# A change to a kernel

A Trainium2 kernel in Tile. Each change is traced through the code before it is run; then its result is given, and at the end why.

## The inputs

From the reference program:

~~~python
D_MODEL = 1024
BATCH = 1
SEQ = 256
DEPTH = 1
D_CONV = D_MODEL // 2
D_POOL = D_MODEL // 2
D_SC = D_MODEL // 2
CONV_A_K = 31
SC_K = 3
POOL_WINDOWS = (2, 4, 8, 16)
N_POOL_GROUPS = len(POOL_WINDOWS)
POOL_GROUP_DIM = D_POOL // N_POOL_GROUPS
POOL_OUT_DIM = D_MODEL // N_POOL_GROUPS
MAX_WINDOW = max(POOL_WINDOWS)
N_BRANCH = 3
PROJ_SPLITS = (D_CONV, 2 * D_CONV, 2 * D_CONV + D_POOL, 2 * D_CONV + D_POOL + D_SC,
               2 * D_CONV + D_POOL + 2 * D_SC, 2 * D_CONV + D_POOL + 3 * D_SC)
D_IN_PROJ = 2 * D_CONV + D_POOL + 3 * D_SC + N_BRANCH * D_MODEL
N_MEM = 256
XATTN_HEADS = 4
XATTN_HEAD_DIM = D_MODEL // XATTN_HEADS
MOE_GROUPS = 4
EXPERTS_PER_GROUP = 4
N_EXPERTS = MOE_GROUPS * EXPERTS_PER_GROUP
EXPERT_TOP_K = 2
D_EXPERT = D_MODEL // 4
EPS = 1e-6
GRID_W = 64
ATT_HEADS = 8
ATT_KV_HEADS = 2
ATT_HEAD_DIM = 64
ATT_Q_DIM = ATT_HEADS * ATT_HEAD_DIM
ATT_KV_DIM = ATT_KV_HEADS * ATT_HEAD_DIM
ATT_BLOCK = 128
ROPE_THETA = 10000.0
X_HEADS = 4
def setup_inputs(seed=0):
    out = dict(first_inputs(seed))
    for name, value in second_inputs(seed + 1).items():
        if name != "x":
            out[name + "_2"] = value
    return out
def setup_inputs(seed=0):
    import zlib
    import numpy as np
    out = dict(_drawn_inputs(seed))
    spreads = {}
    factors = {'pool_scale': 3.448,
     'norm_x_g': 8.0,
     'norm_mem_g': 3.503,
     'b_rg': 28.109,
     'b_re': 22.265,
     'q_norm_g_2': 8.0,
     'k_norm_g_2': 6.54,
     'conv_b_2': 3.912,
     'hg_lb_2': 2.778,
     'hg_out_norm_g_2': 3.006}
    for name, (base, spread) in spreads.items():
        noise = np.random.default_rng([zlib.crc32(name.encode()), seed]).standard_normal(out[name].shape)
        drawn = base * np.exp(spread * noise) if base else spread * noise
        out[name] = jnp.asarray(drawn.astype(out[name].dtype))
    for name, factor in factors.items():
        out[name] = (out[name] * factor).astype(out[name].dtype)
    return out
~~~

## The kernel

This version passes the check below. Parts that the changes do not touch are left out, as marked.

~~~python
import copy
from contextlib import ExitStack, contextmanager
import numpy as np
import concourse.bacc as bacc
import concourse.bass as bass
import concourse.tile as tile
from concourse import mybir
from concourse.bass_utils import run_bass_kernel_spmd
F32 = mybir.dt.float32
F32R = mybir.dt.float32r
U8 = mybir.dt.uint8
AF = mybir.ActivationFunctionType
# ... lines 13 to 15 left out
P = 128
T = 256
D = 1024
EPS = 1e-6
# ... lines 20 to 94 left out
VOFF = {}
# ... lines 96 to 103 left out
        self.dep = [None] * nk
# ... lines 105 to 110 left out
        self.flat = banks
# ... lines 112 to 117 left out
class Task:
    def __init__(self, gen, prio, ready):
        self.gen, self.prio, self.ready = gen, prio, ready
        self.pe, self.on, self.done, self.busy = False, None, False, False
    def at(self):
# ... lines 123 to 129 left out
class Clock:
# ... lines 131 to 148 left out
    def issue(self, eng, cost, reads, writes, lag=0.0):
# ... lines 150 to 157 left out
        for ap in reads:
# ... lines 159 to 164 left out
            else:
                l.append([lo, hi, end, False, eng])
# ... lines 167 to 172 left out
class Engine:
    BASE = (AF.Copy, AF.Identity, AF.Square)
# ... lines 175 to 192 left out
                    c.func = f
            c.issue(self.key, cost, reads, writes)
            return fn(out, *args, **kw)
        return call
class Net:
# ... lines 198 to 204 stand in the diff
        self.dbg = dbg or {}
        self.c = Clock()
        self.V = Engine(self.c, tc.nc.vector, "dve")
        self.S = Engine(self.c, tc.nc.scalar, "act")
        self.rings = {}
        pool = lambda name, bufs, **kw: ctx.enter_context(tc.tile_pool(name=name, bufs=bufs, **kw))
        self.cpool = pool("const", 1)
        self.stg = pool("stg", self.STG)
        self.wsp = pool("wsp", 4)
        self.big = pool("big", 8)
        self.sml = pool("sml", 3)
        self.ps = pool("ps", 8, space=PSUM)
        self.uid = 0
        self.tasks = []
        self.gowner, self.groups = [], []
# ... lines 220 to 225 stand in the diff
            self.pieces.append((name, nk, nc_, off))
            off += P * nk * nc_
        self.used = self.n_dma = self.n_hi = self.n_lo = 0
        self.stage, self.whi, self.wlo = {}, {}, {}
        self.kept = {"stg": self.stage, "whi": self.whi, "wlo": self.wlo}
# ... lines 231 to 234 left out
    def tile(self, pool, shape, dt, tag, bufs):
# ... lines 236 to 242 left out
        ring.append(name)
# ... lines 244 to 253 left out
    def v4(self, dt=F32):
        return self.t4(dt).rearrange("p (a t) -> p a t", a=4)
# ... lines 256 to 259 left out
    def t8(self, dt=F32):
        return self.tile(self.big, [P, 8, T], dt, "t8", 8)
    def t1(self, w=256):
        return self.tile(self.sml, [P, 256], F32, "t1", 4)[:, :w]
    def t2(self, tag="t2", bufs=2, pool=None):
        return self.tile(pool or self.sml, [P, 2, T], F32, tag, bufs)
    def col(self, w, tag="col", bufs=8):
        return self.tile(self.sml, [P, 16 if tag == "col" else 8], F32, tag, bufs)[:, :w]
    def row(self, tag, bufs=1, pool=None):
        return self.tile(pool or self.sml, [P, T], F32, tag, bufs)
    def vec(self, name, i, n=1):
        o, _ = VOFF[name]
        return self.vecs[:, o + i:o + i + n]
# ... lines 273 to 278 left out
    def spawn(self, gen, prio):
        t = Task(gen, prio, self.now)
        self.tasks.append(t)
        self.tasks.sort(key=lambda x: x.prio)
        return t
# ... lines 284 to 294 left out
    def runnable(self, t, late=False):
        at = t.at()
# ... lines 297 to 301 left out
    def wait(*ts):
        yield None, lambda: max(t.ready for t in ts) if all(t.done for t in ts) else None
    def splits(self, urgent):
        c, f = self.c, self.c.free
        for n, eng, lim, tag in ((self.n_lo, "dve", self.LO - 1, ("wlo", self.LO)),
# ... lines 307 to 312 left out
            at = max(c.when([src] + ([self.whi[n]] if eng == "dve" else [])), self.room(*tag))
# ... lines 314 to 323 left out
    def room(self, tag, bufs):
# ... lines 325 to 346 left out
    def cost(self, n):
        name, nk, nc, _ = self.pieces[n]
        return nk * nc / 1024 * (1.3 if name.startswith("w_e") else 2.7)
    def load(self, most=1 << 30):
        while self.n_dma < min(len(self.pieces), most):
            _, nk, nc, off = self.pieces[self.n_dma]
            w = nk * nc
            if len(self.ringed) < self.STG:
                s = self.tile(self.stg, [P, 1024], F32, "stg", self.STG)[:, :w]
# ... lines 356 to 364 left out
    def lend(self, n):
        self.lending = True
        for _ in range(n):
            t = self.t8().rearrange("p a t -> p (a t)")
            self.spare += [t[:, :1024], t[:, 1024:]]
        self.load()
    def reclaim(self):
        self.lending, self.spare = False, []
    def dma(self, eng, out, in_):
        eng.dma_start(out, in_)
        c = self.c
        at = c.when([], [out])
# ... lines 377 to 392 left out
    def need(self, t, until=None):
        while t is not None and not t.done and not (until and until()):
            if self.advance(t):
                continue
            f = self.c.free
            late = min(f["dve"], f["act"])
            at = [x.at() if x.pe else (x.at() if x is t else max(x.at(), late)) - self.AHEAD
                  for x in self.tasks if x.at() is not None]
            at = [x for x in at if x > self.now]
            if at:
                self.skip = min(at)
            else:
                x = next((x for x in [t] + self.tasks if x.at() is not None), None)
                if x is not None:
                    self.step(x)
                else:
                    self.force()
        self.skip = 0.0
# ... lines 411 to 416 left out
    def bank(self, n=1):
        def free():
            if len(self.live) + n > self.banks:
                return None
            ring, busy = self.rings.get((id(self.ps), "b"), []), self.busy()
            idle = sorted(self.c.used(x) for x in ring if x not in busy)
            k = n - 1 - (8 - len(ring))
            return 0.0 if k < 0 else idle[k] if k < len(idle) else None
        yield "pe", free
        bs = [self.bank_tile() for _ in range(n)]
        return bs[0] if n == 1 else bs
    def acquire(self, tag, n, most):
        yield None, lambda: 0.0 if self.held.get(tag, 0) + n <= most else None
        self.held[tag] = self.held.get(tag, 0) + n
# ... lines 431 to 441 left out
    def unbank(self, *bs):
        for b in bs:
            self.live.remove(b.tensor.name)
    def gtile(self):
        self.banks = self.BANKS
        room = lambda: len(self.busy()) <= 6
# ... lines 448 to 451 left out
    def gbanks(self, n):
        self.groups.append([[], None])
        bs = []
        for _ in range(n):
            bs.append(self.tile(self.ps, [P, 512], F32, "b", 8))
# ... lines 457 to 466 left out
    def take(self, name):
        nm, nk, ncol, _ = self.pieces[self.used]
# ... lines 469 to 478 left out
    def settle(self, aps, out):
        at = self.c.when(aps, out)
        while at > self.now + 0.1 and self.advance():
            pass
    def mm(self, out, lhsT, rhs, start, stop):
        n = size(rhs)
        slow = rhs.dtype == F32
        self.c.issue("pe", max(0.107 if slow else 0.027, 0.0022 + n * (4 if slow else 1) / 2400.0), [lhsT, rhs], [out])
        self.nc.tensor.matmul(out, lhsT, rhs, start=start, stop=stop, skip_group_check=True)
# ... lines 488 to 493 left out
        for _ in range(npc):
# ... lines 495 to 524 left out
        for _ in range(npc):
# ... lines 526 to 545 left out
    def split_hi(self, act, k, n, src):
        self.S.copy(act.hi[:, k:k + n], src)
    def split_lo(self, act, k, n, src):
        self.V.tensor_sub(act.lo[:, k:k + n], src, act.hi[:, k:k + n])
        act.mark(k, n)
    def split(self, *args):
        self.split_hi(*args)
        self.split_lo(*args)
# ... lines 554 to 557 left out
    def warm(self, func):
        self.S.activation(self.scrap, self.eps, func)
    def small(self, w):
        return self.col(w) if w <= 16 else self.t1(w) if w <= 256 else self.t2().rearrange("p a t -> p (a t)")[:, :w]
    def seed(self, ms, w, eps=None, out=None):
        s = self.small(w) if out is None else out
        self.S.activation(s, ms, AF.Abs_reciprocal_sqrt, bias=self.eps if eps is None else eps)
        return s
    def newton(self, out, ms, w, seed, eps=EPS):
        a = self.small(w)
        self.V.scalar_tensor_tensor(a, ms, eps, seed, op0=ALU.add, op1=ALU.mult)
        self.V.scalar_tensor_tensor(a, a, -0.5, seed, op0=ALU.mult, op1=ALU.mult)
        self.V.scalar_tensor_tensor(out, a, 1.5, seed, op0=ALU.add, op1=ALU.mult)
    def rsqrt(self, out, ms, w):
        self.newton(out, ms, w, self.seed(ms, w))
    class Sum:
        def __init__(self, net, tag="acc"):
            self.net, self.acc, self.tag, self.tiles, self.n = net, None, tag, [], 0
        def add(self, x, gain=None, keep=None):
# ... lines 577 to 598 left out
    def rms(self, tiles, r, rc=None):
# ... lines 600 to 614 left out
    def memory(self, mem, gname, act, r=None, rc=None):
        m, st = self.t8(), self.Sum(self, "macc")
# ... lines 617 to 629 left out
        act.dep = [t] * 8
        return (self.rms_task(st, t, None, rc, 2), self.rms_task(st, t, r, None, 6)) if r is not None else t
    def k_proj(self, name, act, g, kT, rt, r):
        ps = self.lin(name, act)
        def ev():
            yield from self.wait(rt)
# ... lines 636 to 639 left out
    def v_proj(self, name, act, g, v, rt, rc):
        ps = self.lin_tok(name, act)
        def ev():
            yield from self.wait(rt)
# ... lines 644 to 647 left out
    def softmax(self, ps, scale, nscale):
        nb, sm, rs = [self.col(2, "smx", 16) for _ in range(3)]
        self.V.tensor_reduce(nb, ps, axis=AX.X, op=ALU.max)
# ... lines 651 to 661 left out
    def scales(self, rt, rc, by):
        sc = [self.col(2, "scl", 4) for _ in range(2)]
        def gen():
            yield from self.wait(rt)
# ... lines 666 to 679 left out
    def xhead(self, h, q, kT, v, out, deps, vdep, sc):
        yield from self.wait(*deps)
# ... lines 682 to 733 left out
        self.ones128 = const("ones128", P, 1.0 / 128)
# ... lines 735 to 753 left out
        for _ in range(self.WARM):
# ... lines 755 to 777 left out
    def mixer(self, raw, rt, r, act, keys, values):
        V, S = self.V, self.S
# ... lines 780 to 782 left out
        def a_ev(g, ps):
            yield from self.wait(rt)
# ... lines 785 to 812 left out
        def conv_c():
            for b in range(4):
                yield from self.wait(*c_done[:b // 2 + 1])
# ... lines 816 to 825 left out
        def cb_ev(ps):
            yield from self.wait(cconv)
# ... lines 828 to 832 left out
        def gates(n=2):
# ... lines 834 to 838 left out
            for _ in range(n):
                ps = self.lin(w, act)
                sg = self.v4()
# ... lines 842 to 846 left out
        def c_out(g, ps):
            yield from self.wait(g2[g][1])
# ... lines 849 to 864 left out
        def pool_task():
            yield from self.wait(ud)
# ... lines 867 to 880 left out
        def p_out(g, ps, dep):
            yield from self.wait(g1[g][1], dep)
# ... lines 883 to 904 left out
        mact = self.new_act()
        def a_out(g, ps):
            yield from self.wait(g0[g][1], mdep[g])
# ... lines 908 to 920 left out
        self.drain(*[t for t in mact.dep[4:5]])
        return mact
    def conv_a(self, apad, done, aact):
        V, S = self.V, self.S
        acc = self.v4()
        for g in range(2):
            yield from self.wait(done[g])
            bs = (2 * g, 2 * g + 1)
# ... lines 929 to 937 left out
        aact.dep[0].prio = 0
# ... lines 939 to 946 left out
        st = self.Sum(self, "macc")
# ... lines 948 to 963 left out
    def residual(self, name, act, gname, turn=0):
        nxt = self.new_act() if gname else None
        st = self.Sum(self)
# ... lines 967 to 985 left out
    def rms_task(self, st, after, r, rc=None, prio=0):
        def gen():
            if after is not None:
                yield from self.wait(after)
# ... lines 990 to 995 left out
        V = self.V
        b4 = lambda t: t.to_broadcast([P, 2, 4])
        mx, oh, im = self.pc(1), self.pc(4), self.pc(1)
        V.tensor_reduce(mx, src, axis=AX.X, op=ALU.max)
        V.tensor_tensor(oh, src, b4(mx), op=ALU.is_ge)
        V.tensor_mul(oh, oh, self.idx4[:, None, :].to_broadcast([P, 2, 4]))
        V.tensor_reduce(im, oh, axis=AX.X, op=ALU.max)
        V.tensor_tensor(oh, oh, b4(im), op=ALU.is_equal)
        return mx, oh
    def route(self, rc, sel):
        V, S = self.V, self.S
        bank = yield from self.bank()
# ... lines 1008 to 1027 left out
        eg, sg = self.pc(4), self.pc(1)
# ... lines 1029 to 1043 left out
        V.tensor_reduce(rk, rm, axis=AX.X, op=ALU.add)
# ... lines 1045 to 1054 left out
        V.tensor_reduce(sg, eg, axis=AX.X, op=ALU.add)
        l2 = self.pc(4)
        V.scalar_tensor_tensor(l2, oh1, -3.0e38, ls, op0=ALU.mult, op1=ALU.add)
        _, oh2 = self.first_max(l2)
        V.tensor_add(oh1, oh1, oh2)
        V.tensor_mul(ex, ex, oh1)
        V.tensor_reduce(s2, ex, axis=AX.X, op=ALU.add)
# ... lines 1062 to 1067 left out
    def slot_scalars(self, out, bank, sels):
        n = len(sels)
        b = bank[:, :8 * n].rearrange("p (g e) -> p g e", g=n)[:, :, 0:5]
# ... lines 1071 to 1075 left out
    def expert_hidden(self, h, sc, e, ea):
        s = self.tile(self.ph[0], [P, T], F32, "hs", 2)
        self.S.activation(s, h[:, 0:T], AF.Silu, scale=sc[:, 0:1])
        self.V.scalar_tensor_tensor(s, h[:, T:2 * T], sc[:, 1 + e:2 + e], s, op0=ALU.mult, op1=ALU.mult)
# ... lines 1080 to 1086 left out
    def new_ea(self, bufs=4):
        return [self.tile(self.ph[0], [P, 2, P], F32R, "mea", bufs) for _ in range(2)]
# ... lines 1089 to 1101 left out
    def overflow(self, xh, xl, loads, room):
        V, S = self.V, self.S
        p = self.ph[0]
        ohg, rk = self.routed
        past = p.tile([P, 2, 1], F32, name="past")
# ... lines 1107 to 1115 stand in the diff
            s, hi, lo = st[:, turn[0]:turn[0] + 1024], hl[:, :1024], hl[:, 1024:]
            off = self.pieces[n][3]
            self.nc.sync.dma_start(s, self.a["wstream"][off:off + P * 1024].rearrange("(p w) -> p w", p=P))
            S.copy(hi, s)
            V.tensor_sub(lo, s, hi)
            return hi, lo
        for g in range(4):
            sel = p.tile([P, 2, P], F32R, tag="osel", name=self.name("osel"))
            selT = p.tile([P, T], F32R, tag="oselT", name=self.name("oselT"))
            for i in range(2):
                V.tensor_scalar(sel[:, i], self.iota, past[:, i], ohg[:, i, g:g + 1], op0=ALU.is_equal, op1=ALU.mult)
            b = bank()
# ... lines 1128 to 1131 left out
            self.slot_scalars(sc, bank(), [sel])
            sc = sc[:, 0, 0:5]
            for k in range(8):
                b = bank()[:, :P]
                self.gather(b, xh, xl, sel, k)
                self.gather_split(xg[:, 0, k], xg[:, 1, k], b, k)
            y = gt().flat
            for e in range(4):
                h, k = bank(), 0
                ups, downs = loads[4 * g + e]
                for n in ups:
                    hi, lo = load(n)
                    k = self.up_mm(h, xg[:, 0], xg[:, 1], [(hi[:, c * 512:(c + 1) * 512], lo[:, c * 512:(c + 1) * 512])
                                                           for c in range(2)], k)
                ea = self.new_ea(2)
                for _ in self.expert_hidden(h, sc, e, ea):
# ... lines 1148 to 1151 left out
            for half in range(2):
                cs = slice(half * 512, half * 512 + 512)
                S.copy(yt[:, 0, cs], y[half])
# ... lines 1155 to 1169 left out
        self.S.activation(hi, ps, AF.Copy, scale=g)
        self.V.scalar_tensor_tensor(lo, ps, g, hi, op0=ALU.mult, op1=ALU.subtract)
    def moe(self, st, xdone, fill):
        V, S = self.V, self.S
        p = self.ph[0]
        rc = self.col(2, "rc", 2)
        rt = self.rms_task(st, xdone[1], None, rc)
# ... lines 1177 to 1180 left out
        def xtok():
            for half in range(2):
                yield from self.wait(xdone[half])
# ... lines 1184 to 1193 left out
        def routing():
            yield from self.wait(rt)
            yield from self.route(rc, sel)
        xt, ro = self.spawn(xtok(), 1), self.spawn(routing(), 0)
        selT = p.tile([P, 4, T], F32R, name="selT")
        xgh, xgl = [p.tile([P, 8, 4 * P], F32R, name=n) for n in ("xgh", "xgl")]
        def scalars():
            yield from self.wait(ro)
            b = yield from self.bank()
            self.slot_scalars(sc, b, [sel[:, :, g] for g in range(4)])
            self.unbank(b)
        def selt():
            yield from self.wait(ro)
            for j in range(2):
                b = yield from self.bank()
# ... lines 1209 to 1214 left out
                self.unbank(b)
        def gathers(k):
            yield from self.wait(ro, xt)
            b = yield from self.bank()
# ... lines 1219 to 1221 left out
            self.unbank(b)
        gd = [self.spawn(gathers(k), 1) for k in range(8)]
        sct, sT = self.spawn(scalars(), 2), self.spawn(selt(), 3)
        self.warm(AF.Exp)
        fill()
        self.drain(ro, xt, *gd, sct, sT)
        while self.tasks:
            self.need(self.tasks[0])
        of = lambda nm, e: [i for i, x in enumerate(PLAN) if x[:2] == (nm, e)]
        loads = [(of("w_e_gu", e), of("w_e_down", e)) for e in range(16)]
# ... lines 1232 to 1238 stand in the diff
                self.overflow(xh, xl, loads, room)
        self.c.__dict__.update(clock)
        self.lend(self.LEND)
        with self.phase("moe1"):
            return self.experts(xgh, xgl, sc, selT)
    def experts(self, xgh, xgl, sc, selT):
        V, S = self.V, self.S
        self.warm(AF.Silu)
        dn = [self.bank_now().rearrange("p (a t) -> p a t", a=2) for _ in range(4)]
        def hidden(e):
# ... lines 1249 to 1251 left out
            for _ in range(4):
# ... lines 1253 to 1257 left out
            t = self.groups[-1][1] = self.spawn(self.expert_hidden(h, sc[:, g], e % 4, ea), 0)
            return ea, t
        def combine(g, y, after):
            yt = self.t8(F32R).rearrange("p a t -> p (a t)").rearrange("p (c d) -> p c d", c=2)
            for j in range(2):
                cs = slice(j * 512, j * 512 + 512)
                S.copy(yt[:, 0, cs], y[j])
                V.tensor_sub(yt[:, 1, cs], y[j], yt[:, 0, cs])
                yield
            for m in range(8):
                if m % 4 == 0:
                    yield "pe", lambda: 0.0 if after is None else after.ready if after.done else None
                for c in range(2):
                    self.mm(dn[m // 2][:, m % 2], yt[:, c, m * P:(m + 1) * P], selT[:, g],
# ... lines 1272 to 1274 left out
        for e in range(16):
            (ea, t), nxt = nxt, hidden(e + 1) if e < 15 else None
            if e == self.BACK:
# ... lines 1278 to 1293 left out
    def block1(self):
# ... lines 1295 to 1300 left out
        raw, act, st, r = self.new_act(), self.new_act(), self.Sum(self), self.row("r", 2)
# ... lines 1302 to 1308 left out
        def start():
            yield from self.wait(rt)
            late = None
            for k in range(0, 8, 2):
                h = self.t2()
                for i in range(2):
                    self.V.scalar_tensor_tensor(h[:, i], x[:, k + i], self.vec("norm_mix_g", k + i), r,
                                                op0=ALU.mult, op1=ALU.mult)
                self.split_hi(act, k, 2, h)
                if late:
                    self.split_lo(*late)
                late = act, k, 2, h
                yield
            self.split_lo(*late)
        pt = self.spawn(parts(), 1)
        raw.dep = [pt] * 8
        rt = self.rms_task(st, pt, r, None, 1)
        act.dep = [self.spawn(start(), 1)] * 8
        rm, rmc = self.row("rm"), self.col(2, "rmc", 1)
        vd, kd, mt, tl = [], [], [], []
        def keys(load):
            if load:
                tl.append(self.new_act())
# ... lines 1332 to 1334 left out
            self.spawn(self.router_gain(), 9)
            tl.extend((self.t8(), self.t8().rearrange("p a t -> p (a t)").rearrange("p (i d) -> p i d", i=2)))
            for g in range(2):
                kd.append(self.k_proj("w_xkv", tl[0], g, tl[1], mt[1], rm))
        def values():
            vd.append(self.v_proj("w_xkv", tl[0], len(vd), tl[2], mt[0], rmc))
        with self.phase("mix", t4=8, pad=2, padw=286):
            mact = self.mixer(raw, rt, r, act, keys, values)
        act, st, xd = self.residual("w_o", mact, "norm_x_g", 4)
        rc = self.col(2, "rc", 2)
        rt = self.rms_task(st, xd[1], None, rc)
        self.show("x1", x)
        with self.phase("xattn", t4=2):
            o = self.xattn("w_xq", act, rt, rc, tl[1], tl[2], kd, vd, values)
            self.drain(*o.dep)
        mem2 = self.new_act()
        self.rm2, self.rmc2 = self.row("rm"), self.col(2, "rmc", 1)
        self.mt2 = self.memory(self.a["memT_2"], "mem_norm_g_2", mem2, self.rm2, self.rmc2)
        _, st, xd = self.residual("w_xo", o, None)
# ... lines 1354 to 1359 stand in the diff
        return dn
    def between(self, dn):
        V, x = self.V, self.x
        gg = self.cpool.tile([P, 8], F32, name="gg")
        V.tensor_mul(gg, self.vec("norm_f_g", 0, 8), self.vec("pre_mix_g_2", 0, 8))
        act = self.new_act()
        st, sg = self.Sum(self), self.Sum(self, "macc")
        r, rc, rf = self.row("r", 2), self.col(2, "rc", 2), self.row("rl")
        def first():
# ... lines 1369 to 1375 left out
            for j in range(4):
                k = 2 * j
                st.add(x[:, k:k + 2])
                sg.add(x[:, k:k + 2], lambda i: self.vec("norm_f_g", k + i))
                yield
            self.warm(AF.Abs_reciprocal_sqrt)
            b, c = bs = yield from self.bank(2)
            self.mean_bc(b[:, :T], st.acc, self.ones1024)
            self.mean_bc(c[:, :T], sg.acc, self.ones1024)
            yield
            def mix(o, w):
                m = self.small(w)
                V.tensor_scalar(m, b[:, o:o + w], EPS, None, op0=ALU.mult)
                V.tensor_add(m, m, c[:, o:o + w])
                return m, self.seed(m, w, self.eps2)
            m, s = mix(0, T)
            self.mean_col(b[:, T:T + 2], st.acc)
            self.mean_col(c[:, T:T + 2], sg.acc)
            self.newton(r, m, T, s, EPS * EPS)
            self.seed(b[:, :T], T, out=rf)
            both.extend((mix(T, 2), bs))
        both = []
        def second():
            yield from self.wait(t)
            (m, s), bs = both
            self.newton(rc, m, 2, s, EPS * EPS)
            yield
            self.newton(rf, bs[0][:, :T], T, rf)
            self.unbank(*bs)
        def scale():
            yield from self.wait(t2)
            for k in range(8):
                V.scalar_tensor_tensor(x[:, k], x[:, k], self.vec("norm_f_g", k), rf, op0=ALU.mult, op1=ALU.mult)
                yield
# ... lines 1410 to 1416 stand in the diff
        flat = lambda t: t.rearrange("p a t -> p (a t)")
        lbv = self.vec("hg_lb_2", 0, 16).rearrange("p (d l b) -> p d l b", d=2, l=2)
        mx = self.col(8).rearrange("p (d b) -> p d b", d=2)
        e = self.col(16).rearrange("p (d l b) -> p d l b", d=2, l=2)
        lb = self.cpool.tile([P, 2, 4], F32, name="lb")
        lbm = self.cpool.tile([P, 2, 4], F32, name="lbm")
        def bounds():
# ... lines 1424 to 1427 left out
            V.tensor_add(lb, e[:, :, 0], e[:, :, 1])
            V.reciprocal(lb, lb)
            V.tensor_mul(lb, lb, e[:, :, 0])
            V.tensor_scalar(lbm, lb, -1.0, 1.0, op0=ALU.mult, op1=ALU.add)
            yield
        bt = self.spawn(bounds(), 3)
        p = self.ph[0]
        w = "w_in_2"
        f, kk, qq = [self.t8().rearrange("p (d a) t -> p d a t", d=2) for _ in range(3)]
        q = self.v4()
        sg = self.v4()
        vt = p.tile([P, 2, 640], F32, name="vt")
        qa, ka = self.v4(), self.row("ka", 1, p)
        def f_ev(d, ps):
            yield from self.wait(rt, bt)
            for s in self.PAIRS:
                V.tensor_mul(f[:, d, s], ps[:, s], self.bc(r, 2))
# ... lines 1445 to 1453 stand in the diff
                V.tensor_mul(dst[:, s], ps[:, s], self.bc(r, 2))
                if fin is not None:
                    S.activation(dst[:, s], dst[:, s], fin)
                yield
        sqs, deps = [], {"v": []}
        def a_ev(ps):
            for s in self.PAIRS:
                S.copy(qa[:, s], ps[:, s])
                sq = self.t2("sq", 2)
                S.activation(sq, ps[:, s], AF.Square)
                sqs.append(sq)
                yield
        deps["a"] = self.evac(a_ev(self.lin(w, act)))
        def k_ev(ps):
            yield from self.wait(rt)
            V.tensor_mul(ka, ps[:, 0], r)
            yield
# ... lines 1471 to 1477 stand in the diff
        def v_ev(g, ps):
            yield from self.wait(rct)
            for i in range(2):
                S.activation(vt[:, i, g * 320:(g + 1) * 320], ps[i][:, :320], AF.Copy, scale=rc[:, i:i + 1])
            yield
        for g in range(2):
            deps["v"].append(self.evac(v_ev(g, self.lin_tok(w, act))))
        def g_ev(ps):
            yield from self.wait(deps["k"])
            V.tensor_mul(sg[:, 3], ps[:, 0], r)
            S.activation(sg, sg, AF.Silu)
# ... lines 1489 to 1491 left out
        mact = self.mact = self.new_act()
        self.need(self.sgd)
        self.banks = self.MORE
        self.need(heads)
        for b in range(4):
            mact.dep[b] = self.pairs[b]
# ... lines 1498 to 1504 stand in the diff
    def gqa(self, qa, ka, vt, deps, sqs, rt, rc):
        V, S = self.V, self.S
        rq, rk = self.v4(), self.row("rk", 1, self.ph[0])[:, None]
        self.pairs, self.mact = [], None
        def pair(b):
            yield from self.acquire("prob", 2, 4)
            bs = yield from self.bank(2)
            sc = [x.rearrange("p (a t) -> p a t", a=2) for x in bs]
            probs = []
            for j in range(2):
                rows = slice(64 * j, 64 * j + 64)
                for i in range(2):
                    self.mm(sc[j][:, i], rq[rows, b, i * P:(i + 1) * P], rk[rows, 0], i == 0, True)
            yield
            for j in range(2):
                p = yield from self.softmax(sc[j], *[t[:, :, b, j] for t in qs])
                probs.append(p)
                self.unbank(bs[j])
                yield
            yield None, lambda: 0.0 if len(deps["v"]) == 2 else None
            yield from self.wait(*deps["v"])
            yield from self.acquire("probT", 2, 2)
            pTs = []
            for j in range(2):
                pT = yield from self.transpose_p(probs[j])
                pTs.append(pT)
                yield
            self.held["prob"] -= 2
            ob = yield from self.bank()
            o = ob[:, :T]
            for j in range(2):
                rows = slice(64 * j, 64 * j + 64)
                for m in range(2):
                    self.mm(o[rows], vt[:, m, 64 * j:64 * j + 64], pTs[j][:, m], m == 0, m == 1)
            self.held["probT"] -= 2
            yield
            S.copy(qa[:, b], o)
            self.unbank(ob)
            yield None, lambda: None if self.mact is None else 0.0
            mact = self.mact
            S.copy(mact.hi[:, b], qa[:, b])
            V.tensor_sub(mact.lo[:, b], qa[:, b], mact.hi[:, b])
            mact.mark(b)
        yield from self.wait(deps["a"], rt)
        b = yield from self.bank()
        ms = b[:, :16].rearrange("p (i b j) -> p i b j", i=2, b=4)
        for n in range(4):
            for i in range(2):
                self.mm(ms[:, i, n], sqs[n // 2][:, n % 2, i * P:(i + 1) * P], self.seg2, n == 0 and i == 0, True)
        yield
        qs = [self.col(16).rearrange("p (i b j) -> p i b j", i=2, b=4) for _ in range(2)]
        fl = [t.rearrange("p i b j -> p i (b j)") for t in qs]
        rb = rc[:, :, None].to_broadcast([P, 2, 8])
# ... lines 1558 to 1560 left out
        self.unbank(b)
        V.tensor_mul(m3, m3, rb)
        self.rsqrt(ri, m2, 16)
        V.tensor_mul(r3, r3, rb)
        V.tensor_scalar(fl[0], r3, 1.0 / 8, None, op0=ALU.mult)
        V.tensor_scalar(fl[1], r3, -1.0 / 8, None, op0=ALU.mult)
        yield
        swap = [i ^ 1 for i in range(32)]
        for n in range(0, 4, 2):
            x, y = qa[:, n:n + 2], rq[:, n:n + 2]
            sw = self.t2()
            V.stream_shuffle(sw, x, swap)
            V.scalar_tensor_tensor(y, x, self.vec("q_norm_g_2", 0), self.bc(self.cos, 2), op0=ALU.mult, op1=ALU.mult)
            V.scalar_tensor_tensor(sw, sw, self.vec("q_norm_sw", 0), self.bc(self.sin, 2), op0=ALU.mult, op1=ALU.mult)
            V.tensor_add(y, y, sw)
            yield
        yield from self.wait(deps["k"])
        sq = self.t2("sq", 2)[:, 0]
        S.activation(sq, ka, AF.Square)
        b = yield from self.bank()
        self.mm(b[:, :T], self.seg64, sq, True, True)
        yield
        rr = self.t1()
        self.rsqrt(rr, b[:, :T], T)
        self.unbank(b)
        V.scalar_tensor_tensor(ka, ka, self.vec("k_norm_g_2", 0), rr, op0=ALU.mult, op1=ALU.mult)
        sw = self.t1()
        V.stream_shuffle(sw, ka, swap)
# ... lines 1589 to 1595 stand in the diff
        yield from self.wait(*deps["f"], deps["q"])
        fl = [flat(f[:, d]) for d in range(2)]
        kf, kb = flat(kk[:, 0]), flat(kk[:, 1])
        qb, qf = flat(qq[:, 0]), flat(qq[:, 1])
        at = self.t8().rearrange("p (i n) t -> p i n t", i=2)
        V.tensor_mul(qf, flat(q), fl[0])
        V.tensor_mul(qb, flat(q), fl[1])
# ... lines 1603 to 1612 left out
        def prod(lhs, rhs):
            b = yield from self.bank()
# ... lines 1615 to 1619 left out
        for i in range(2):
            b, bt = yield from prod(lambda n: ds(xs, n, i), lambda n: ds(flat(q), n, i))
            yield
            S.copy(at[:, i, :, i * P:(i + 1) * P], bt)
            self.unbank(b)
# ... lines 1625 to 1633 left out
        for n_, h in enumerate(LEVELS):
# ... lines 1635 to 1641 left out
            for i in range(2):
                b = yield from prod(lambda n: xs[:, n * T + i * P:n * T + (i + 1) * P], lambda n: mixed(n, i, h))
                banks.append(b)
# ... lines 1645 to 1653 left out
            for i in range(2):
                dst, (b, bt) = at[:, i, :, i * P:(i + 1) * P], banks[i]
# ... lines 1656 to 1661 left out
                self.unbank(b)
            yield
        for si in range(2):
            kx, qx = ((kf, qf), (kb, qb))[si]
            b, bt = yield from prod(lambda n: ds(kx, n, si), lambda n: ds(qx, n, 1 - si))
            yield
            S.copy(at[:, si, :, (1 - si) * P:(2 - si) * P], bt)
# ... lines 1669 to 1696 stand in the diff
        if end:
            self.warm(AF.Abs_reciprocal_sqrt)
        for k, b in banks:
            st.add(b, keep="acc" if k == 6 else "sq" if k == 4 and len(banks) == 2 else None)
            yield
            for i in range(2):
                if end:
                    V.tensor_scalar(y[:, k + i], b[:, i], self.vec(gname, k + i), None, op0=ALU.mult)
                else:
                    S.activation(y[:, k + i], b[:, i], AF.Copy, scale=self.vec(gname, k + i))
            yield
    def lin_post(self, name, act, gname, gnext, fill=None, col=False, together=False):
        y, st = self.t8(), self.Sum(self, "macc")
        both = self.lin_both(name, act, 2) if together else None
        for g in range(2):
            ps = next(both) if together else self.lin(name, act)
            t = self.evac(self.squared(st, y, [(4 * g + 2 * j, ps[:, 2 * j:2 * j + 2]) for j in range(2)], gname))
        return self.post(y, st, t, gnext, fill, col)
    def post(self, y, st, after, gnext, fill=None, col=False):
        V, x = self.V, self.x
        nxt = self.new_act() if gnext else None
        sx = self.Sum(self)
        r = self.row("rl")
# ... lines 1720 to 1726 stand in the diff
                for s in ss:
                    V.tensor_add(x[:, s], x[:, s], y[:, s])
                    for k in range(s.start, s.stop):
                        if gnext:
                            self.split_gain(nxt, x, self.vec(gnext, k), k)
# ... lines 1732 to 1734 left out
            if gnext:
                for k in range(0, 8, 2):
                    sx.add(x[:, k:k + 2])
# ... lines 1738 to 1740 left out
        ft = self.spawn(fin(), 0)
        if not gnext:
            self.need(ft)
            return None
        nxt.dep = [ft] * 8
        if col:
            rc = self.col(2, "rc", 2)
            return nxt, self.rms_task(sx, ft, None, rc), rc
# ... lines 1749 to 1769 left out
    def ffn(self, act, rt, r):
        V, S = self.V, self.S
        def hidden(i, ps, ea):
            yield from self.wait(rt)
# ... lines 1774 to 1777 left out
            for s in self.PAIRS:
                V.tensor_mul(u[:, s, 1:257], ps[:, s], self.bc(r, 2))
                for m in (s.start, s.start + 1):
                    S.activation(c[:, m], u[:, m, 0:T], AF.Identity, scale=self.vec("conv_w_2", col(m) * 3),
                                 bias=self.vec("conv_b_2", col(m)))
                yield
            for m in range(4):
                for j in (1, 2):
                    V.scalar_tensor_tensor(c[:, m], u[:, m, j:j + T], self.vec("conv_w_2", col(m) * 3 + j), c[:, m],
                                           op0=ALU.mult, op1=ALU.add)
# ... lines 1788 to 1791 left out
            self.split(ea, 0, 2, c[:, 0:2])
# ... lines 1793 to 1799 left out
        for i in range(0, 22, 2):
            if i < 18:
                ahead.append(group(i + 4))
            ea = ahead.pop(0)
            if dn is None:
                self.need(ea.dep[0])
                dn = [self.bank_now().rearrange("p (a t) -> p a t", a=2) for _ in range(4)]
            self.down(dn, "w_down_2", ea, i == 0, i == 20)
        y, st = self.t8(), self.Sum(self, "macc")
        def ev():
            yield from self.squared(st, y, [(2 * j, dn[j]) for j in range(4)], "post_ffn_g_2")
            self.live = []
        return y, st, self.spawn(ev(), 0)
    def block2(self, dn, out):
        self.out = out
        act, rt, rct, r, rc = self.between(dn)
        vd = []
        def fill():
            vd.append(self.v_proj("w_xkv_2", mem2, len(vd), v, self.mt2[0], self.rmc2))
# ... lines 1819 to 1825 stand in the diff
            act, rt, rc = self.lin_post("w_out_2", mact, "post_mix_g_2", "pre_x_g_2", fill, col=True,
                                       together=True)
        self.show("x5", self.x)
        with self.phase("xattn2", t4=2):
            o = self.xattn("w_xq_2", act, rt, rc, self.kT2, v, self.kd2, vd, fill)
            self.drain(*o.dep)
        act, rt, r = self.lin_post("w_xo_2", o, "post_x_g_2", "pre_ffn_g_2")
        self.show("x6", self.x)
        with self.phase("ffn", t4=2, pad=2, padw=258):
            y, st, t = self.ffn(act, rt, r)
        self.post(y, st, t, None)
# ... lines 1837 to 1843 left out
def constants():
# ... lines 1845 to 1850 left out
    pair = (np.arange(P) % 64) // 2
    sign = np.where(np.arange(P) % 2 == 0, -1.0, 1.0)
    c[:, 128:384] = np.cos(ang)[:, pair].T
    c[:, 384:640] = (np.sin(ang)[:, pair] * sign).T
# ... lines 1855 to 1905 left out
def kernel(**inputs):
    arrays = layout(inputs)
    nc = bacc.Bacc("TRN2", target_bir_lowering=False, num_devices=1)
    aps = {k: nc.dram_tensor(k, a.shape, mybir.dt.from_np(a.dtype), kind="ExternalInput").ap()
# ... lines 1910 to 1916 left out
~~~

## The check

Each version is built for the chip and then run in the instruction-level simulator with its race detector on. The run must end, and the outputs must be finite and agree with the reference within bounds. A version can fail by a data race, a semaphore race, a deadlock, NaN or inf, wrong values, a read of memory that it has not written, or a refusal by the build. The simulator fills memory that was never written with NaN and refuses most reads of bytes that still belong to an earlier tile. Tile gives a tile its slot at its first write; tiles of one tag take their slots in the order in which the code first writes them, while other ready work may be reordered; a deadlock over slots is found when the kernel is built.

## Change 1, to the kernel above

~~~diff
--- before.py
+++ after.py
@@ -198,7 +198,7 @@
     BANKS, MORE = 4, 6
     HI, LO, STG = 4, 3, 6
     AHEAD = 1.5
-    LEND, BACK = 3, 14
+    EARLY, LEND, BACK = 2, 2, 14
     MARGIN = 2.0
     def __init__(self, ctx, tc, aps, dbg=None):
         self.ctx, self.tc, self.nc, self.a = ctx, tc, tc.nc, aps
@@ -220,6 +220,7 @@
         self.banks = self.BANKS
         self.skip = 0.0
         self.live, self.held = [], {}
+        self.scaled = None
         self.pieces, off = [], 0
         for name, _, rows, cols in PLAN:
             nk, nc_ = len(rows) // P, len(cols)
@@ -1107,9 +1108,9 @@
         V.tensor_scalar(past, rk, float(-P), None, op0=ALU.add)
         bank = lambda: self.ps.tile([P, 512], F32, tag="b", name=self.name("b_"))
         gt = lambda: Group([bank() for _ in range(2)])
-        st, hl, xg, yt = [t.rearrange("p a t -> p (a t)") for t in room]
+        st, hl, xg = [t.rearrange("p a t -> p (a t)") for t in room]
+        yt = xg.rearrange("p (c d) -> p c d", c=2)
         xg = xg.rearrange("p (c k t) -> p c k t", c=2, k=8)
-        yt = yt.rearrange("p (c d) -> p c d", c=2)
         turn = [0]
         def load(n):
             turn[0] ^= 1024
@@ -1232,7 +1233,7 @@
         ET = mybir.EngineType
         most = self.nc.values_load(self.most[0:1, 0:1], engines=[ET.PE, ET.Activation, ET.DVE, ET.SP],
                                    min_val=0, max_val=T)
-        room = [self.t8()] + [self.t8(F32R) for _ in range(3)]
+        room = [self.t8()] + [self.t8(F32R) for _ in range(2)]
         clock = copy.deepcopy(self.c.__dict__)
         with self.phase("ovf"):
             with self.tc.If(most > P):
@@ -1354,6 +1355,7 @@
         self.show("x2", x)
         self.kT2 = self.t8()
         def fill2():
+            self.lend(self.EARLY)
             self.kd2 = [self.k_proj("w_xkv_2", mem2, g, self.kT2, self.mt2[1], self.rm2) for g in range(2)]
         with self.phase("moe"):
             dn = self.moe(st, xd, fill2)
@@ -1410,7 +1412,7 @@
         t = self.spawn(first(), 0)
         t2 = self.spawn(second(), 1)
         act.dep = [t] * 8
-        self.xt = self.spawn(scale(), 8)
+        self.scale = scale
         return act, t, t2, r, rc
     def mixer2(self, act, rt, rct, r, rc):
         V, S = self.V, self.S
@@ -1445,9 +1447,9 @@
                 S.activation(f[:, d, s], f[:, d, s], AF.Sigmoid)
                 yield
             for b in range(4):
-                V.tensor_scalar(f[:, d, b], f[:, d, b], lbm[:, d, b:b + 1], lb[:, d, b:b + 1],
-                                op0=ALU.mult, op1=ALU.add)
-            yield
+                S.activation(f[:, d, b], f[:, d, b], AF.Identity, scale=lbm[:, d, b:b + 1], bias=lb[:, d, b:b + 1])
+                if b % 2:
+                    yield
             S.activation(flat(kk[:, d]), flat(f[:, d]), AF.Identity, scale=-1.0, bias=1.0)
         def mul_r(dst, ps, fin=None):
             for s in self.PAIRS:
@@ -1471,7 +1473,7 @@
             V.tensor_mul(sg[:, 0], ps[:, 1], r)
             V.tensor_mul(sg[:, 1:3], ps[:, 2:4], self.bc(r, 2))
         deps["k"] = self.evac(k_ev(self.lin(w, act)))
-        heads = self.spawn(self.gqa(qa, ka, vt, deps, sqs, rct, rc), 2)
+        heads = self.spawn(self.gqa(qa, ka, vt, deps, sqs, rct, rc), 0)
         deps["f"] = [self.evac(f_ev(d, self.lin(w, act))) for d in range(2)]
         deps["q"] = self.evac(mul_r(q, self.lin(w, act), AF.Silu))
         deps["hg"] = hg = self.spawn(self.hgrn(f, kk, qq, q, vt, sg, deps), 1)
@@ -1498,7 +1500,7 @@
             mact.dep[4 + b] = hg
         self.need(hg)
         for b in range(4):
-            mact.dep[4 + b] = self.tails[b // 2]
+            mact.dep[4 + b] = self.tails[0]
         while any(t in self.tasks for t in self.pairs):
             self.need(next(t for t in self.pairs if t in self.tasks))
         return mact
@@ -1589,7 +1591,7 @@
         V.tensor_mul(rk[:, 0], ka, self.cos)
         V.tensor_mul(sw, sw, self.sin)
         V.tensor_add(rk[:, 0], rk[:, 0], sw)
-        self.pairs = [self.spawn(pair(b), 2) for b in range(4)]
+        self.pairs = [self.spawn(pair(b), 1) for b in range(4)]
     def hgrn(self, f, kk, qq, q, vt, sg, deps):
         V, S = self.V, self.S
         flat = lambda t: t.rearrange("p a t -> p (a t)")
@@ -1669,28 +1671,45 @@
             self.unbank(b)
         yield None, lambda: None if self.mact is None else 0.0
         mact = self.mact
-        def tail(n):
-            bb = yield from self.bank()
-            b = bb.rearrange("p (a t) -> p a t", a=2)
-            for j in range(2):
-                for i in range(2):
-                    self.mm(b[:, j], vt[:, i, 128 + (n + j) * P:128 + (n + j + 1) * P], at[:, i, n + j],
-                            j == 0 and i == 0, i == 1)
-            yield
-            sq, buf = self.t2("sq", 2), self.v4()
-            o, rr = buf[:, 0:2], buf[:, 2:4]
-            S.activation(sq, b, AF.Square)
-            V.tensor_mul(o, b, sg[:, n:n + 2])
-            self.unbank(bb)
-            mb = yield from self.bank()
-            self.mm(mb, self.ones128, flat(sq), True, True)
-            yield
-            self.rsqrt(flat(rr), mb, 512)
-            self.unbank(mb)
-            V.scalar_tensor_tensor(o, o, self.vec("hg_out_norm_g_2", 0), rr, op0=ALU.mult, op1=ALU.mult)
-            self.split(mact, 4 + n, 2, o)
+        def tails():
+            bs, sqs, os, rs = [], [], [], []
+            for n in (0, 2):
+                bb = yield from self.bank()
+                b = bb.rearrange("p (a t) -> p a t", a=2)
+                for j in range(2):
+                    for i in range(2):
+                        self.mm(b[:, j], vt[:, i, 128 + (n + j) * P:128 + (n + j + 1) * P], at[:, i, n + j],
+                                j == 0 and i == 0, i == 1)
+                bs.append(bb)
+            yield
+            self.warm(AF.Abs_reciprocal_sqrt)
+            for n, bb in zip((0, 2), bs):
+                b = bb.rearrange("p (a t) -> p a t", a=2)
+                sq, buf = self.t2("sq", 2), self.v4()
+                S.activation(sq, b, AF.Square)
+                V.tensor_mul(buf[:, 0:2], b, sg[:, n:n + 2])
+                self.unbank(bb)
+                sqs.append(sq)
+                os.append(buf[:, 0:2])
+                rs.append(flat(buf[:, 2:4]))
+            mbs = yield from self.bank(2)
+            for sq, mb in zip(sqs, mbs):
+                self.mm(mb, self.ones128, flat(sq), True, True)
+            yield
+            for rr, mb in zip(rs, mbs):
+                self.seed(mb, 512, out=rr)
+            for n, o, rr, mb in zip((0, 2), os, rs, mbs):
+                self.newton(rr, mb, 512, rr)
+                self.unbank(mb)
+                V.scalar_tensor_tensor(o, o, self.vec("hg_out_norm_g_2", 0), rr.rearrange("p (a t) -> p a t", a=2),
+                                       op0=ALU.mult, op1=ALU.mult)
+                self.split_hi(mact, 4 + n, 2, o)
+                if n:
+                    yield
+                    self.split_lo(mact, 4, 2, os[0])
+            self.split_lo(mact, 6, 2, os[1])
         yield from self.wait(*deps["v"], self.sgd)
-        self.tails = [self.spawn(tail(n), 1) for n in (0, 2)]
+        self.tails = [self.spawn(tails(), 1)]
     def squared(self, st, y, banks, gname):
         V, S = self.V, self.S
         end = banks[-1][0] == 6
@@ -1720,7 +1739,7 @@
         self.need(after, lambda: st.n == 4)
         rt = self.rms_task(st, None, r)
         def fin():
-            yield from self.wait(rt, after)
+            yield from self.wait(rt, after, *([self.scaled] if self.scaled else []))
             for ss in ((slice(0, 1), slice(1, 2)), (slice(2, 4),), (slice(4, 6),), (slice(6, 8),)):
                 for s in ss:
                     V.tensor_mul(y[:, s], y[:, s], self.bc(r, s.stop - s.start))
@@ -1819,7 +1838,7 @@
         with self.phase("mix2", t4=6):
             mact = self.mixer2(act, rt, rct, r, rc)
             self.show("x4", self.x)
-            self.need(self.xt)
+            self.scaled = self.spawn(self.scale(), 8)
             mem2 = self.new_act()
             self.memory(self.a["memT_2"], "mem_norm_g_2", mem2)
             v = self.t8().rearrange("p a t -> p (a t)").rearrange("p (i d) -> p i d", i=2)
~~~

### Trace

1. Hunks in order.
- Constants: `EARLY` = 2 is new, `LEND` goes 3 to 2; tag "t8" (8 slots).
- `self.scaled = None` is new.
- `overflow`: `room` has three tiles; `yt` becomes a view of `xg`.
- `moe`: `room` is one F32 and two F32R "t8" tiles.
- `fill2`: `self.lend(self.EARLY)` before the `k_proj` calls.
- `between`: `scale` is stored, not spawned.
- `f_ev`: the affine on `f` moves from VectorE to ScalarE, with pointer scale and bias.
- `heads` priority 2 to 0.
- `mact.dep[4 + b]` points at `self.tails[0]`.
- `pair` priority 2 to 1.
- `tail(n)` twice becomes one `tails()`; tags "sq", "t4", "t2", PSUM "b".
- `fin` also waits on `self.scaled`.
- `block2`: `scale` is spawned at priority 8 after `mixer2`.

2. `newton(rr, mb, 512, rr)`: is the seed destroyed before its last use? `newton` writes `a` twice and writes `out` only in its third line, an elementwise op that reads `seed` at the same addresses. With w = 512, `small` gives a flattened "t2" tile of 2 × 256 = 512 columns, matching `mb` [P, 512]. `seed(mb, 512, out=rr)` writes `rr` fully before the first read. Each `newton` line takes at most one tensor from PSUM (`mb` in the first line), which the Trainium skill page "PSUM — Partial Sum Buffer" allows for VectorE. The values equal the former `rsqrt`: seed with bias `self.eps`, then `newton` with `EPS`.

3. Layout in `tails`. `os` holds `buf[:, 0:2]`, `rs` holds `flat(buf[:, 2:4])`; the halves are disjoint. Trip n = 0: `newton`, `unbank`, scale of `o`, `split_hi(mact, 4, 2, o)`. Trip n = 2: the same, `split_hi(mact, 6, ...)`, yield, `split_lo(mact, 4, 2, os[0])`. After the loop comes `split_lo(mact, 6, 2, os[1])`. Every `lo` follows its `hi`, and blocks 4 to 7 are all written. `mark` sits in `split_lo`, so no block is marked before both parts exist. `self.tails` has one entry and only index 0 is used in the printed lines.

4. PSUM flags. In each `bb`, `start` is set only at j = 0, i = 0. That clears the bank's bits; j = 0, i = 1 adds; j = 1, i = 0 lands on columns 256 to 511 with clear bits and overwrites; j = 1, i = 1 adds. The two `bb` are separate tiles, and each `mb` gets one matmul with `True, True`.

5. PSUM count. `tails` takes one bank, then waits for a second while holding the first. Can it starve? `self.banks` is `MORE` = 6 from `mixer2`, unless `gtile` resets it to 4. A `pair` holds two score banks, frees both after `softmax` before it waits on "probT", and frees `ob` before its last wait. The `acquire("prob", 2, 4)` line caps active pairs at two. No pair waits on `tails`, so held banks return. Both `bs` are unbanked before `self.bank(2)`, so the peak is two. ScalarE `Square` and VectorE `tensor_mul` read the same bank `b`; Tile serialises two engines on one bank within a tile, and likewise `seed` and `newton` on `mb`.

6. Tag "sq", 2 slots. `tails` writes two tiles, both read by the matmuls on `mbs`. Between the writes and the reads lies the yield in `self.bank(2)`. Can a third "sq" write fall there? `gqa` allocates its "sq" tile earlier, and `mixer2` runs `self.need(heads)` before `self.need(hg)`. `hgrn` spawns `tails` only after `self.mact` is set, just ahead of `self.need(self.sgd)` and `self.need(heads)`; with `heads` now at priority 0 and waiting on `deps["a"]`, `rt`, `deps["k"]` and PSUM banks, its "sq" use likely comes far earlier than the end of `hgrn`. `squared` uses `st.add`, whose lines are left out, but it runs on the output of "w_out_2", which needs all of `mact`.

7. Tag "t4", 6 slots in "mix2". Allocated: `q`, `sg`, `qa`, `rq`, then two `buf`: six. Other uses inside `hgrn` are left out. The old code also drew two `buf`; now both are live together with `sg`, `qa` and `rq`, which is five, with `q` dead after the products. That fits.

8. Tag "t2", 2 slots: each `newton` uses one `a`, dead at its third line. No yield falls inside `newton`.

9. ScalarE affine. An activation computes `func(scale * in + bias)`, so `Identity` gives `lbm * f + lb`, as before. Both pointers are fp32 [P, 1] slices in SBUF, written by `bounds`, on which `f_ev` waits (`self.wait(rt, bt)`). The in-place write is elementwise. `kk = 1 - f` follows all four writes in code.

10. Deferred `scale`. Who reads `x` scaled? `fin` does `x += y` and now waits on `self.scaled`, which is set in `block2` before `lin_post` calls `post`. `mixer2` works from `act`, not `x`, in the printed lines. `self.show("x4", self.x)` saw no guaranteed scaling before either, since `need(self.xt)` followed it. Later `fin` tasks wait on a finished task.

11. Tag "rl", 1 slot. `rf` in `between` and `r` in `post` share it. Can `r` be written before `scale` reads `rf`? `post` allocates `r`, and `rms_task(st, None, r)` at priority 0 writes it after the output projection. `scale` is spawned before `lin_post`, is ready at once, and has eight short trips at priority 8. If it lags, the code writes `r` on VectorE before the last read of `rf`; the tile then needs the single slot while `rf` still has readers. Whether the ring in `self.tile` or the order of `advance` prevents this is in lines left out. `need` advances other tasks while waiting, and two projection groups plus `memory` lie between, so idle VectorE time exists. A lagging `scale` has no dependence on `r`.

12. `yt` aliasing `xg`. Both views cover 2048 elements: 2 × 8 × 128 and 2 × 1024. Per group g, gathers write all `xg[:, c, k]`, four experts read them, then `yt` is written from `y` after the last down matmul. Group g + 1 rewrites every k before reading. Same tile, so the accesses are tracked; both uses are F32R.

13. Tag "t8", 8 slots, in `moe`. Before: `kT2`, the `mem2` activation, four `room` tiles. Now: two lent tiles plus three `room` tiles, one more at the `If`. `x`, `xh`, `xl` may add; their allocation and the size of `new_act` are left out, so the total cannot be formed. With `mem2` as two tiles the sum is 1 + 2 + 2 + 3 = 8, and `mem2` is dead after `k_proj`. In `experts`, lent tiles go from 3 to 4, beside `kT2` and `yt`. The load, ring and `reclaim` lines that decide this are left out.

14. Forecast. No printed line yields a certain fault. Possible ones, by order met: a slot deadlock on "t8" (step 13), then on "rl" (step 11), both found at build. The riskiest new access is the read of `x` in `fin` after the deferred scaling, closed by `self.wait(rt, after, *([self.scaled] ...))`. The version is expected to pass.

Verdict before the run: it passes the check (chance of passing: 70 in 100).

### Result

The version passed the check.

## Why change 1 passed

A near version deadlocked:

~~~text
DeadlockException: Deadlock detected!
Tile t21300_8407 (needed by I-8408, InstTensorScalarPtr from kernel.py::195) is waiting for a slot of tag 't2' of pool 'sml' (bufs=2); all of that tag's slots are held by t21298_8403, t21299_8405.
Tile stg1306_8491 (needed by I-8492, InstDMACopy from kernel.py::375) is waiting for a slot of tag 'stg' of pool 'stg' (bufs=6); all of that tag's slots are held by stg1195_7895, stg1198_7913, stg1202_7936, stg1207_7959, stg1287_8343, stg1295_8397.
If the tiles on a line above must be live at the same time, raise bufs= for their tag or give some of them another tag.
  line 1930, in kernel: with tile.TileContext(nc) as tc:
~~~

From that version to this one:

~~~diff
--- before.py
+++ after.py
@@ -1697,7 +1697,8 @@
                 self.mm(mb, self.ones128, flat(sq), True, True)
             yield
-            seeds = [self.seed(mb, 512) for mb in mbs]
-            for n, o, rr, mb, s in zip((0, 2), os, rs, mbs, seeds):
-                self.newton(rr, mb, 512, s)
+            for rr, mb in zip(rs, mbs):
+                self.seed(mb, 512, out=rr)
+            for n, o, rr, mb in zip((0, 2), os, rs, mbs):
+                self.newton(rr, mb, 512, rr)
                 self.unbank(mb)
                 V.scalar_tensor_tensor(o, o, self.vec("hg_out_norm_g_2", 0), rr.rearrange("p (a t) -> p a t", a=2),
~~~

The place where the near version failed is tag "t2" in `tails`, which has two slots (`bufs=2`). At width 512, `small` draws a "t2" tile. The rule comes from the code and the message: tiles of one tag that must be live together cannot outnumber its slots.

The near version wrote `seeds = [self.seed(mb, 512) for mb in mbs]`. Each `seed` without `out` takes a "t2" tile, so both slots fill. The first `newton` then asks for a third through `a = self.small(w)`. A seed is last read in the third line of its `newton`, which needs `a`, so no slot is freed. The message fits: `t21300_8407`, needed by `I-8408`, an `InstTensorScalarPtr`, waits for "t2", held by `t21298_8403` and `t21299_8405`. The three names run in sequence, as the two seeds followed by `a` do, and the diff removes exactly those two seed tiles. The "stg" line is likely a consequence. The build gave no program.

This version writes `self.seed(mb, 512, out=rr)`, where `rr` is half of a "t4" tile. `tails` then draws "t2" only for `a`, one per `newton`. Passing `rr` as both `out` and `seed` holds because `out` is written only in the third line, element by element at the addresses read. The old `tail` needed two "t2" tiles, one seed and one `a`, with no yield inside `rsqrt`.

On a chip. No chip run of this version is shown, and a pass in the simulator leaves that open.

The trace in hindsight. Steps 2 and 8 decided it: the seed goes into `rr`, and each `newton` draws one "t2" tile. Step 5 has one false sentence: `acquire("prob", 2, 4)` caps only the pairs that hold "prob" at two, and `self.held["prob"] -= 2` comes before a pair takes `ob`, so a third pair can be active; this did not change the outcome. The final ranking left "t2" out, though the near version failed there. Step 13's total of 8 rested on a guessed size of `mem2`, and the step itself said the total could not be formed; steps 6, 7 and 11 rested partly on left-out lines. The completed build settles the slot doubts on "t8", "rl", "sq" and "t4". The value check settles the `yt` alias only if `most > P` held in the run, which is not shown.

To carry over. When a change merges two sequential tasks so that both first stages run before either second stage, count per tag the tiles live at once, including those drawn inside helpers such as `small`, against `bufs`. Check whether a held tile's last reader itself needs another slot of that tag.
